# A change to a kernel

A Trainium2 kernel in raw Bass. Each change is traced through the code before it is run; then its result is given, and at the end why.

## The inputs

From the reference program:

~~~python
D_MODEL = 1024
BATCH = 1
SEQ = 512
DEPTH = 1
DEC_BATCH = 8
DEC_SEQ = 1
PAST_LEN = 2048
PAGE_SIZE = 128
N_Q_HEADS = 8
N_KV_HEADS = 2
Q_PER_KV = N_Q_HEADS // N_KV_HEADS
HEAD_DIM = 64
WINDOW = 128
Q_BLOCK = 128
N_BUCKETS = 32
MAX_DISTANCE = 128
N_DELTA_HEADS = 4
DK = 128
DV = 128
CONV_W = 4
CHUNK = 64
N_KEYS = 128
N_EXPERTS = N_KEYS * N_KEYS
PEER_HEADS = 8
PEER_KEY_DIM = 256
PEER_HALF = PEER_KEY_DIM // 2
PEER_TOPK = 16
PEER_BLOCK = 256
RMS_EPS = 1e-6
N_ADA = 6
ATTN_Q_W = N_Q_HEADS * HEAD_DIM
ATTN_KV_W = N_KV_HEADS * HEAD_DIM
DELTA_QK_W = N_DELTA_HEADS * DK
DELTA_V_W = N_DELTA_HEADS * DV
CONV_DIM = 2 * DELTA_QK_W + DELTA_V_W
IN_WIDTHS = (ATTN_Q_W, ATTN_KV_W, ATTN_KV_W, CONV_DIM, N_DELTA_HEADS, N_DELTA_HEADS, DELTA_V_W, D_MODEL, D_MODEL)
IN_W = sum(IN_WIDTHS)
kernel_name = 'hybrid_swa_gdn_peer_step'
~~~

The reference program's inputs, by name, type and shape:

~~~text
x_prompt: float32 [1, 512, 1024]
x_sample: float32 [8, 1, 1024]
cache_swa_k: float32 [1, 8, 128, 2, 64]
cache_swa_v: float32 [1, 8, 128, 2, 64]
state_conv: float32 [1, 8, 3, 1536]
state_delta: float32 [1, 8, 4, 128, 128]
c_prompt: float32 [1, 1024]
c_sample: float32 [8, 1024]
rel_bias: float32 [32, 8]
w_ada: float32 [1, 1024, 6144]
b_ada: float32 [1, 6144]
g_pre_mix: float32 [1, 1024]
g_post_mix: float32 [1, 1024]
g_pre_ffn: float32 [1, 1024]
g_post_ffn: float32 [1, 1024]
w_in: float32 [1, 1024, 4872]
attn_sinks: float32 [1, 8]
w_conv: float32 [1, 4, 1536]
a_log: float32 [1, 4]
dt_bias: float32 [1, 4]
delta_norm: float32 [1, 128]
w_att_out: float32 [1, 512, 1024]
w_delta_out: float32 [1, 512, 1024]
w_out: float32 [1, 1024, 1024]
w_query: float32 [1, 1024, 2048]
sub_keys: float32 [1, 2, 128, 128]
expert_u: float32 [1, 16384, 1024]
expert_v: float32 [1, 16384, 1024]
~~~

## The kernel

This version passes the check below. Parts that the changes do not touch are left out, as marked.

~~~python
from contextlib import ExitStack
from collections import namedtuple
import numpy as np
import concourse.bass as bass
from concourse import mybir
ALU = mybir.AluOpType
ACT = mybir.ActivationFunctionType
AX = mybir.AxisListType
F32 = mybir.dt.float32
U32 = mybir.dt.uint32
P = 128
D = 1024
KT = D // P
SEQ = 512
NT = SEQ // P
NB = 8
# ... lines 17 to 19 left out
HQ, HD = 8, 64
HG = 4
DH = 4
# ... lines 23 to 25 left out
PH = 8
TOPK = 16
NKEY = 128
SLOTS = 7
NQ = 4
# ... lines 31 to 36 left out
SCORES_AT = [1, 4, 7, 10]
def front_order():
    later = iter(range(B_ADA1, B_ADA1 + B_ADA2))
    order = [("ada", m) for m in range(B_ADA1)] + [("ada", next(later)) for _ in range(EARLY)]
    for m, block in enumerate([("q", m) for m in range(B_Q)] + [("c", m) for m in range(B_CONV)]):
        order += [block] + [("ada", next(later)) for _ in range(BEHIND[m])]
# ... lines 43 to 50 stand in the diff
CHUNK = 4
class Steps:
    def __init__(self, eng, own):
        self.eng, self.own, self.n = eng, own, {}
    def __call__(self, ins, sem=None):
        sem = self.own if sem is None else sem
# ... lines 57 to 59 left out
class Ring:
    def __init__(self, eng, banks, full, free):
        self.eng, self.banks, self.full, self.free, self.n = eng, banks, full, free, 0
    def to_fill(self):
        if self.n >= len(self.banks):
            self.eng.wait_ge(self.free, self.n - len(self.banks) + 1)
        self.n += 1
        return self.banks[(self.n - 1) % len(self.banks)]
    def to_read(self):
        self.eng.wait_ge(self.full, self.n + 1)
        self.n += 1
        return self.banks[(self.n - 1) % len(self.banks)]
def build(nc, I, O):
    with ExitStack() as ctx:
        def sb(name, shape, dt=F32):
            return ctx.enter_context(nc.sbuf_tensor(name, shape, dt))
        def sem(name):
            return ctx.enter_context(nc.semaphore(name))
        consts = sb("consts", [P, C_W])
        cols = sb("cols", [P, K_W])
        onehot = sb("onehot", [33, 384])
        relx = sb("relx", [33, HQ])
        rels = sb("rels", [33, NB * HQ])
# ... lines 83 to 93 stand in the diff
        def at(lo, *shape):
            v = arena[:, lo:lo + int(np.prod(shape))]
            if len(shape) == 2:
                v = v.rearrange("p (a b) -> p a b", b=shape[1])
            if len(shape) == 3:
                v = v.rearrange("p (a b c) -> p a b c", b=shape[1], c=shape[2])
            return v
        x_t = at(X0, NT + 1, D)
        hT = at(HT0, KT, TOK)
        wplace = [at(WB0 + D * i, D) for i in range(4)] + [at(E0 + 2408, D)] + [at(R0 + D * i, D) for i in range(4)]
        brow1, brow2 = at(GA0 + 2 * D, 2 * D)[0:1], at(GB0, 4 * D)[0:NCOND]
        grow, mrow1, mrow2 = at(KV0, 4 * D)[0:NCOND], at(Z0, 2 * D)[0:NCOND], at(X0, 4 * D)[0:NCOND]
        ct = at(CT0, CT_N, TOK)
        qT = at(QT0, 4, TOK)
        zT = at(Z0, DH, TOK)
        gaT, gb0, gbL = at(GA0, KT, TOK), at(GB0, KT, P), at(GB0, KT, TOK - P)
# ... lines 110 to 112 left out
        bias = at(R0, HQ, 256)
        wnat = at(Z0, KT, NAT_W)
# ... lines 115 to 130 left out
        E1, E2 = at(GB0 + 1024, 2, 512), at(GB0 + 2048, 2, 512)
        strips = at(E0 + 3880, 2, 512)
        kqs = at(E0 + D + 416, 2, 32)
        vd, sdv = at(E0, NB, P)[0:NB], [at(E0 + D + 32 * i, 32) for i in range(13)]
        sgx = at(E0 + D + 96, 64)
        kn8, vn8 = at(E0 + 3880, 512)[0:NB], at(E0 + 3880 + 512, 512)[0:NB]
        wfirst = [at(R0 + 2048 * i, KT, 256) for i in range(3)]
# ... lines 138 to 144 stand in the diff
        qry0 = at(X0 + D, 2 * PH, P)
        qryL = [at(GA0, PH, TOK - P), at(HT0, PH, TOK - P)]
        ring = [at(CT0 + 2 * D * i, 2 * D) for i in range(5)] + [at(E0, 2 * D), at(R0 + 6144, 2 * D)]
        sc = at(R0 + 4096, 2 * PH * NKEY)
        rep = [at(R0 + D * j, D) for j in range(NQ)]
        h2sb = at(GB0, D)
        E4g = at(E0 + 2 * D, 2, 4 * NQ * 32)
# ... lines 152 to 159 left out
        qs = at(X1 + 536, 2, PH * NB)
# ... lines 161 to 163 left out
        S = consts[:, C_LE:C_LE + 256].rearrange("p (a j m) -> p a j m", a=2, j=NQ)
        egs = consts[:, C_ONE:C_ONE + 64].rearrange("p (a c) -> p a c", a=2)
        cur = consts[:, C_ONE + 64:C_ONE + 96].bitcast(U32).rearrange("p (a c) -> p a c", a=2)
        scs = at(GB0 + D, 2, NKEY)
        def sm(lo, n):
            return small[:, lo:lo + n]
        ssx, rstd, eps, eps128 = sm(0, 8), sm(8, 8), sm(16, 1), sm(17, 1)
# ... lines 171 to 179 left out
        dot = sm(270, 8).rearrange("p (a j) -> p a j", j=NQ)
        gel = sm(278, 8).rearrange("p (a j) -> p a j", j=NQ)
        svv = sm(318, 32)
        parts4 = sm(206, 6)
        dbank = [ctx.enter_context(nc.psum_tensor(f"dbank{i}", [P, 512], F32)) for i in range(4)]
        abank = [ctx.enter_context(nc.psum_tensor(f"abank{i}", [P, 512], F32)) for i in range(2)]
        fsum = [ctx.enter_context(nc.psum_tensor(f"fsum{i}", [P, 512], F32)) for i in range(2)]
        def sums_of(t):
            return fsum if ORDER.index(t) % 2 == 0 else dbank[0:2]
        names = """first_sc kqs_ready strips_ready masks_in mod_full dring_full dring_free aring_full aring_free w_used consts_in cols_in cT_in x_in wnat_in bias_in
# ... lines 190 to 194 left out
            g2_in sg2_in mx_ready mr_ready fs_ready fr_ready h2_ready h2T_ready qry_ready  sc_ready scs_ready best_ready gexp_ready eg_ready
            egs_ready cur_ready E4g_ready rep_ready h2sb_ready dots_done gelu_done diag_ready f_out y_ready
            out_small out_k out_delta out_deltas out_y dve_step act_step pool_step""".split()
        s = namedtuple("Semaphores", names)(*(sem(n) for n in names))
        w_full = [sem(f"w_full{i}") for i in range(9)]
        ring_in = [sem(f"ring_in{i}") for i in range(SLOTS)]
        ring_used = [sem(f"ring_used{i}") for i in range(SLOTS)]
        ROWS = [P] * NT + [NB]
# ... lines 203 to 211 stand in the diff
        def last_tick(i):
            return i == len(TICKS) - 1 or TICKS[i + 1][1] != TICKS[i][1]
        def ended(i, behind):
            if 0 <= i - behind < len(TICKS) and last_tick(i - behind):
                return TICKS[i - behind][1]
# ... lines 217 to 219 left out
        def replicated(i):
            for t in range(NT - 1):
                b = max(n for n, x in enumerate(TICKS) if x[1] == t)
                if i in (b - 3, b - 2, b + 1, b + 2):
                    return t + 1, (b - 3, b - 2, b + 1, b + 2).index(i)
            return None
        def unit_of(t, h):
            return UNITS.index((t, h))
        def rows(t):
            return slice(0, P if t < NT else NB)
# ... lines 230 to 232 left out
        FIRST_AT = {GATE_FROM - 1 + 2 * m: PH + m for m in range(PH)}
# ... lines 234 to 236 left out
        QUERY = {(47 + 2 * m if m < 8 else 64 + 3 * (m - 8)): m for m in range(2 * PH)}
# ... lines 238 to 250 left out
        def pieces(u, t, k):
            if u + 2 >= len(UNITS):
# ... lines 253 to 260 left out
        def exp_at(u, t, k):
            if u + 1 == LATE and k == 1:
                return LATE
            if u + 2 < len(UNITS) and u + 2 != LATE and k == (3 if t == NT else 6 if u + 1 == LATE else 4):
                return u + 2
            return None
        def select_at(u, k):
            return u + 1 < len(UNITS) and k == (2 if u + 1 == LATE else 0)
        MEANS = []
        for i in range(64):
            for e, n in mixes_at(i):
                if e == 3:
                    MEANS.append(("n", n))
            if i in NORMAL:
                MEANS.append(("x", NORMAL[i]))
        def mean_at(kind, n):
            return 3 + MEANS.index((kind, n))
# ... lines 278 to 283 left out
        STREAM = (list(range(N_QRY + 8)) + [n for m in range(PH) for n in (N_QRY + 8 + m, front_order().index(("b", m)))]
                  + list(range(N_QRY, N_QRY + B_QRY)))
        USED = (list(range(N_OD)) + [N_QRY + 5 + m for m in range(B_OD)] + [N_OD + 1 + m for m in range(8)]
                + list(range(N_QRY + 9, N_AGAIN + B_QRY + 1)))
# ... lines 288 to 291 left out
        def _(pool):
            step = Steps(pool, s.pool_step)
            def row(lo, n, times=NCOND):
                return bass.AP(tensor=I["rows"].tensor, offset=lo, ap=[[0, times], [1, n]])
            pool.dma_start(cT[:, :, :], I["cT"]).then_inc(s.cT_in, 16)
            pool.dma_start(x_t[:, 0:NT, :], I["x"].rearrange("(t p) d -> p t d", p=P)).then_inc(s.x_in, 16)
            pool.dma_start(x_t[0:NB, NT, :], I["xs"]).then_inc(s.x_in, 16)
            pool.dma_start(consts[:, 0:C_LVL], I["consts"][:, 0:C_LVL]).then_inc(s.consts_in, 16)
# ... lines 300 to 302 left out
            pool.dma_start(consts[:, C_LVL:C_W], I["consts"][:, C_LVL:C_W]).then_inc(s.masks_in, 16)
            pool.dma_start(onehot[:, :], I["onehot"]).then_inc(s.masks_in, 16)
            pool.dma_start(cols[:, :], I["cols"]).then_inc(s.cols_in, 16)
            pool.dma_start(relx[0:32, :], I["rel"]).then_inc(s.cols_in, 16)
            pool.dma_start(cst, I["cst"]).then_inc(s.cst_in, 16)
# ... lines 308 to 310 left out
            pool.dma_start(wnat, I["wnat"]).then_inc(s.wnat_in, 16)
            pool.dma_start(skt[:, :, :], I["skt"]).then_inc(s.skt_in, 16)
            pool.wait_ge(s.ext_ready, 1)
            pool.dma_start(I["skew"][:, 0:ROLLS, :], bext[:, :].unsqueeze(1).to_broadcast([HQ, ROLLS, 384])).then_inc(s.ext_out, 16)
# ... lines 315 to 319 left out
            for c0, cache, win, last in ((0, "kc", "ks", "kp"), (P, "vc", "vs", "vp")):
                pool.dma_start(O[win][:, 0:WIN - 1, :], I[cache][:, 1:WIN, :]).then_inc(s.out_k, 16)
                pool.dma_start(O[win][:, WIN - 1, :], nat[0:NB, NT, c0:c0 + P]).then_inc(s.out_k, 16)
                pool.dma_start(O[last], nat[:, NT - 1, c0:c0 + P]).then_inc(s.out_small, 16)
            pool.wait_ge(s.conv_out, CT_N)
            pool.dma_start(O["convp"], cpo[:, :, :]).then_inc(s.out_small, 16)
            pool.dma_start(O["convs"], cso).then_inc(s.out_small, 16)
            pool.wait_ge(s.out_k, 64)
            pool.dma_start(keyc, O["ks"].rearrange("b w c -> w b c")).then_inc(s.keyc_in, 16)
            pool.dma_start(valc, O["vs"].rearrange("b w c -> w b c")).then_inc(s.valc_in, 16)
            pool.wait_ge(s.mrows_ready, 8)
            pool.dma_start(I["mod"], mrow2).then_inc(s.mod_out, 16)
            pool.wait_ge(s.mod_out, 16)
            pool.dma_start(sdel, I["sdel"]).then_inc(s.sdel_in, 16)
            pool.wait_ge(s.sd_ready, 1)
            pool.dma_start(O["deltas"], sdel).then_inc(s.out_deltas, 16)
            n = 0
            for i, (u, t, h, k) in enumerate(TICKS):
# ... lines 338 to 346 left out
                for j, kk in slots(t, k):
                    if n >= SLOTS:
                        pool.wait_ge(ring_used[n % SLOTS], n // SLOTS)
                    c = 4 * j + kk if t < NT else 4 * kk + j
                    pool.indirect_dma_start(ring[n % SLOTS], None, I["euv"],
                                            bass.IndirectOffsetOnAxis(cur[:, u % 2, c:c + 1], 0)).then_inc(ring_in[n % SLOTS], 16)
# ... lines 353 to 356 left out
        def _(act):
            step = Steps(act, s.act_step)
            aring = Ring(act, abank, s.aring_full, s.aring_free)
            A = act.activation
# ... lines 361 to 435 left out
            for m in range(2 * DH):
                if m >= 2:
                    act.wait_ge(s.l2_done, m - 1)
                for lo, hi in PARTS:
                    empty(rnb[:, m % 2, lo:hi], slice(0, hi - lo), func=ACT.Sqrt,
                          bias=eps128 if m < DH else eps, scale=float(P) if m < DH else 1.0)
# ... lines 442 to 463 left out
            for ch in range(NT):
                if ch == 2:
                    b = aring.to_read()
                    step(A(attT[:, :, SEQ:TOK], b[:, 0:32].rearrange("p (b g) -> p g b", g=HG), ACT.Copy), s.aring_free)
# ... lines 468 to 475 left out
            for lv in range(1, 7):
# ... lines 477 to 479 left out
                if lv == 1:
                    b = aring.to_read()
                    step(A(sdv[0], b[:, 0:32], ACT.Exp))
                    step(A(sdv[1], b[:, 32:64], ACT.Copy), s.aring_free)
# ... lines 484 to 487 left out
                if lv == 3:
                    empty(sdv[2], slice(0, 32), func=ACT.Sqrt, bias=eps, scale=1.0 / P)
                    act.sem_inc(s.sa_ready, 1)
            def mixed(t, e):
                if t < NT:
                    empty(h2_all[t][:, e * 256:(e + 1) * 256], slice(0, 256))
                else:
                    b = aring.to_read()
                    for j in range(4):
                        c0 = e * 256 + 64 * j
                        step(A(h2_all[NT][0:NB, c0:c0 + 64], b[32 * j:32 * j + NB, 0:64], ACT.Copy), s.act_step if j < 3 else s.aring_free)
                act.sem_inc(s.mx_ready, 1)
            def means(t, src, junk_):
                r = rows(t)
                step(A(junk_[r, :], src[r, :], ACT.Square, accum_out=ssx[r, t:t + 1]))
                step(A(rstd[r, t:t + 1], ssx[r, t:t + 1], ACT.Sqrt, bias=eps[r, :], scale=1.0 / D), s.mr_ready)
# ... lines 504 to 509 left out
            def root_o(ch):
                act.wait_ge(s.o_ready, ch + 1)
                step(A(rms4, rms4, ACT.Sqrt, bias=eps, scale=1.0 / P), s.orms_ready)
# ... lines 513 to 518 left out
            def part_squares(src, lo, hi, n):
                step(A(t2[:, lo:hi], src[:, lo:hi], ACT.Square, accum_out=parts4[:, n:n + 1]))
            def added(n, before):
                step(A(parts4[:, n:n + 1], parts4[:, n:n + 1], ACT.Identity, bias=before, scale=1.0 / D))
            def root_of(n, before):
                step(A(rstd[:, 0:1], parts4[:, n:n + 1], ACT.Sqrt, bias=before, scale=1.0 / D), s.mr_ready)
            for e in range(4):
                mixed(0, e)
                part_squares(h2_all[0], 256 * e, 256 * e + 256, e)
                if e < 3:
                    added(e, parts4[:, e - 1:e] if e else eps)
                if e == 2:
                    new_values()
            root_of(3, parts4[:, 2:3])
            act.wait_ge(s.xs_ready, 1)
            part_squares(x_t[:, 0, :], 0, 512, 4)
            added(4, eps)
            act.wait_ge(s.xs_ready, 2)
            part_squares(x_t[:, 0, :], 512, D, 5)
            root_of(5, parts4[:, 4:5])
            carried_query()
            root_o(2)
            def root_f(t):
                r = rows(t)
                act.wait_ge(s.fs_ready, ORDER.index(t) + 1)
                step(A(rstd[r, 7:8], ssx[r, 7:8], ACT.Sqrt, bias=eps[r, :], scale=1.0 / D), s.fr_ready)
            def summed(t, n):
                r, f = rows(t), sums_of(t)
# ... lines 547 to 557 stand in the diff
                else:
                    for g in range(2):
                        empty(h2T[t > 0][:, 4 * g:4 * g + 4, max(t - 1, 0) * P:max(t, 1) * P])
                act.sem_inc(s.h2T_ready, 1)
            def first_query(m):
                empty(qry0[:, m, :], slice(0, P))
                act.sem_inc(s.qry_ready, 1)
            def query(m):
                b = aring.to_read()
                step(A(qryL[m // PH][:, m % PH, :], b[:, 0:TOK - P], ACT.Copy))
                step(A(qs[:, m % 2, NB * (m // 2):NB * (m // 2) + NB], b[:, SEQ - P:TOK - P], ACT.Copy), s.aring_free)
# ... lines 569 to 574 left out
            def best_exp(u):
                r = slice(0, P if UNITS[u][0] < NT else PH * NB)
                act.wait_ge(s.best_ready, u + 1)
                A(gexp[r, :], best[r, :], ACT.Exp, bias=nbest[r, :], accum_out=gsum[r, :]).then_inc(s.gexp_ready, 1)
            def select(u):
                if u >= 2:
                    act.wait_ge(s.cur_ready, u - 1)
                    act.wait_ge(s.E4g_ready, u - 1)
                wide = 32 if UNITS[u][0] < NT else 16
                empty(egs[:, u % 2, 0:wide], slice(0, wide))
# ... lines 585 to 589 left out
            def woven(i):
# ... lines 591 to 595 left out
                if OD_FROM <= i < OD_FROM + KT:
                    empty(gbL[:, i - OD_FROM, :], slice(0, TOK - P))
                if i in GATE_AT:
                    if GATE_AT[i] >= 2:
                        act.wait_ge(s.merged_ready, GATE_AT[i] - 1)
                    empty(gate_b[:, GATE_AT[i] % 2, :], slice(0, TOK - P), func=ACT.Sigmoid)
# ... lines 602 to 604 left out
                for e, n in mixes_at(i):
                    mixed(LATER[n], e)
                    if e == 3:
                        means(LATER[n], h2_all[LATER[n]], at(GB0 + 2 * D, D))
                if i in NORMAL:
                    act.wait_ge(s.xs_ready, NORMAL[i] + 3)
                    means(LATER[NORMAL[i]], x_t[:, LATER[NORMAL[i]], :], at(GB0 + 2 * D, D) if NORMAL[i] < 2 else at(GA0, D))
# ... lines 612 to 621 left out
                if t == 1 and h == 7 and k == 4:
                    empty(scs[0:PH * NB, :, :], slice(0, 2 * NKEY), slice(0, PH * NB))
# ... lines 624 to 626 left out
            for m in range(8):
# ... lines 628 to 630 left out
                if m == 1:
                    empty(sc[:, 0:256], slice(0, 256))
                    act.sem_inc(s.first_sc, 1)
                if m == 3:
                    empty(sc[:, 256:512], slice(0, 256))
# ... lines 636 to 641 left out
            for j in range(NQ):
# ... lines 643 to 646 left out
            for i, (u, t, h, k) in enumerate(TICKS):
                if exp_at(u, t, k) is not None:
                    best_exp(exp_at(u, t, k))
                if k == 0:
                    act.wait_ge(s.E4g_ready, u + 1)
                for j, kk in slots(t, k):
                    q, place = n // NQ, n % NQ
                    act.wait_ge(s.dots_done, n + 1)
# ... lines 655 to 665 stand in the diff
                    select(u + 1)
                if ended(i, 1) is not None:
# ... lines 668 to 675 stand in the diff
            aring = Ring(pe, abank, s.aring_full, s.aring_free)
            stream = [0]
            def mm(out, lhsT, rhs, first=True, last=True):
                return pe.matmul(out, lhsT, rhs, start=first, stop=last)
            def weights():
                n = USED.index(stream[0])
# ... lines 682 to 687 left out
            def project(x, parts=PARTS):
                w = weights()
                for i, (lo, hi) in enumerate(parts):
                    b = aring.to_fill()
# ... lines 692 to 695 left out
                    last.then_inc(s.aring_full, 1)
            mod_at, mod_bank = [0], [None]
            def modulation(blocks):
                for _ in range(blocks):
                    at_, half = divmod(mod_at[0] % (4 * CHUNK), 2)
                    if mod_at[0] % (4 * CHUNK) == 0:
                        mod_bank[0] = fsum[mod_at[0] // (4 * CHUNK) - 1] if mod_at[0] else dring.to_fill()
                    mod_at[0] += 1
                    w = weights().rearrange("p k m -> p (k m)")
                    for j in range(CHUNK):
                        last = pe.matmul(mod_bank[0][32 * j:32 * j + NCOND, half * 256:half * 256 + 256], cT[:, at_, :],
                                         w[:, j * 256:(j + 1) * 256], start=at_ == 0 and half == 0,
                                         stop=at_ == KT - 1 and half == 1, skip_group_check=True)
                        if j == 0:
                            block_before_used(last)
                    if at_ == KT - 1 and half == 1:
                        if mod_at[0] == B_ADA1:
                            pe.wait_ge(s.consts_in, 16)
                            pe.wait_ge(s.rows_in, 32)
                            for j in range(CHUNK):
                                last = pe.matmul(mod_bank[0][32 * j:32 * j + NCOND, :], consts[0:1, C_ONE:C_ONE + NCOND],
                                                 brow1[0:1, 512 * j:512 * j + 512], start=False, stop=True, skip_group_check=True)
                        last.then_inc(s.dring_full if mod_at[0] == B_ADA1 else s.mod_full, 1)
            def turned_in(ring_, full, k):
                b = ring_.to_fill()
                for t in range(NT):
                    last = pe.transpose(b[:, t * P:(t + 1) * P], x_t[:, t, k * P:(k + 1) * P], ident)
# ... lines 723 to 726 left out
            for k in (1, 3):
                turned_in(aring, s.aring_full, k)
# ... lines 729 to 731 left out
            for k in range(2 * KT):
                last = pe.transpose(b[:, NCOND * k:NCOND * (k + 1)], mrow1[:, k * P:(k + 1) * P], consts[0:NCOND, 0:NCOND])
            last.then_inc(s.dring_full, 1)
            for k in (0, 2, 5, 4, 7, 6):
                if k % 2:
                    turned_in(aring, s.aring_full, k)
# ... lines 738 to 740 left out
            for k in range(KT):
                last = pe.transpose(b[:, k * NB:(k + 1) * NB], x_t[0:NB, NT, k * P:(k + 1) * P], consts[0:NB, 0:NB])
# ... lines 743 to 745 left out
            b = aring.to_fill()
            mm(b[0:HQ, 0:384], relx[:, :], onehot[:, :]).then_inc(s.aring_full, 1)
# ... lines 748 to 753 left out
            for t in range(NT + 1):
# ... lines 755 to 757 left out
                last.then_inc(s.aring_full, 1)
# ... lines 759 to 770 left out
            def probabilities(blk):
                parts = heads_and_halves(blk)
                pe.wait_ge(s.prob_ready, blk + 1)
                for i in range(len(parts) // 4):
# ... lines 775 to 777 left out
                    last.then_inc(s.aring_full, 1)
            def values_weighed(blk):
# ... lines 780 to 786 left out
                last.then_inc(s.aring_full, 1)
            for m in range(CT_N):
                project(hT)
                if m == 0:
# ... lines 791 to 794 left out
                    last.then_inc(s.aring_full, 1)
# ... lines 796 to 811 left out
            for m in range(2 * DH):
                pe.wait_ge(s.sq_ready, m + 1)
                for lo, hi in PARTS:
                    b = aring.to_fill()
                    mm(b[:, 0:hi - lo], ones, sqb[:, m % 2, lo:hi]).then_inc(s.aring_full, 1)
# ... lines 817 to 828 left out
            def decays(ch):
                here = slice(ch * P, (ch + 1) * P)
                pe.wait_ge(s.mg_ready, ch + 1)
                b = aring.to_fill()
                mm(b[:, :], le, mgt[:, ch % 2, :]).then_inc(s.aring_full, 1)
# ... lines 834 to 836 left out
                last.then_inc(s.aring_full, 1)
# ... lines 838 to 850 left out
            last.then_inc(s.aring_full, 1)
# ... lines 852 to 875 left out
            pe.transpose(b[:, 0:64], prob[0:64, 0, 0:P], consts[0:64, 0:64]).then_inc(s.dring_full, 1)
# ... lines 877 to 886 left out
            last.then_inc(s.aring_full, 1)
# ... lines 888 to 913 left out
            for lv in range(1, 7):
                for ch in range(NT):
# ... lines 916 to 921 left out
                    last.then_inc(s.aring_full, 1)
                if lv == 1:
                    pe.wait_ge(s.sg_ready, 1)
                    b = aring.to_fill()
                    mm(b[:, 0:64], consts[0:NB, C_ONE:C_ONE + P], sgx[0:NB, :]).then_inc(s.aring_full, 1)
                    pe.wait_ge(s.sdel_in, 16)
                    pe.wait_ge(s.kqs_ready, 1)
                    for pair in range(2):
# ... lines 930 to 937 left out
                        last.then_inc(s.aring_full, 1)
# ... lines 939 to 946 left out
                if lv == 3:
# ... lines 948 to 954 left out
                    mm(b[:, 0:32], ones, sdv[10]).then_inc(s.aring_full, 1)
# ... lines 956 to 981 left out
            def first_deltas(half):
                if half == 0:
                    pe.wait_ge(s.od_done, 1)
                for m in (2 * half, 2 * half + 1):
# ... lines 986 to 989 left out
                    for c in range(2):
                        for k in range(4):
                            c0 = P * (2 * (m % 2) + c)
# ... lines 993 to 1000 left out
            def other_deltas(c):
# ... lines 1002 to 1008 left out
                last.then_inc(s.aring_full, 1)
            def mix(t, e):
# ... lines 1011 to 1024 left out
                last.then_inc(s.aring_full, 1)
            def state_products(ch):
                here = slice(ch * P, (ch + 1) * P)
# ... lines 1028 to 1060 left out
            def turned(t):
                if t:
                    pe.wait_ge(s.h2_ready, LATER.index(t) + 3)
                if t == NT:
# ... lines 1065 to 1067 left out
                    last.then_inc(s.aring_full, 1)
# ... lines 1069 to 1077 left out
            def scores(t, g):
                pe.wait_ge(s.qry_ready, 4 * g + 4 + (2 * PH if t else 0))
# ... lines 1080 to 1084 left out
                last.then_inc(s.aring_full, 1)
            def first_scores(half):
# ... lines 1087 to 1090 left out
                last.then_inc(s.aring_full, 1)
            def select(u):
                pe.wait_ge(s.eg_ready, u + 1)
                b = aring.to_fill()
                if UNITS[u][0] < NT:
                    for j in range(NQ):
                        for k in range(4):
                            last = pe.matmul(b[32 * k:32 * k + 32, 8 * j:8 * j + 8], ident[:, 32 * j:32 * j + 32], pick[:, :, 4 * k:4 * k + 4],
                                             start=True, stop=True, skip_group_check=True)
                else:
                    for k in range(2):
                        last = pe.matmul(b[64 * k:64 * k + 64, 0:16], consts[0:64, 0:64], pick[0:64, :, 8 * k:8 * k + 8],
                                         start=True, stop=True, skip_group_check=True)
                last.then_inc(s.aring_full, 1)
            def replicate(t, j):
                for g in range(2):
                    b = aring.to_fill()
                    for k in range(4):
                        last = pe.matmul(b[32 * k:32 * k + 32, :], ident[:, 32 * j:32 * j + 32], h2_all[t][:, g * 512:(g + 1) * 512],
                                         start=True, stop=True, skip_group_check=True)
                    last.then_inc(s.aring_full, 1)
            def woven(i):
# ... lines 1113 to 1134 left out
                if t == 1 and h == 5 and k == 2:
                    for g in range(2):
                        b = aring.to_fill()
                        mm(b[:, :], consts[0:NB, C_8P:C_8P + P], h2_all[NT][0:NB, g * 512:(g + 1) * 512]).then_inc(s.aring_full, 1)
                if t == 1 and h == 7 and k == 4:
                    pe.wait_ge(s.qry_ready, 4 * PH)
                    b = aring.to_fill()
                    for e in range(2):
                        last = mm(b[0:PH * NB, e * P:(e + 1) * P], qs[:, e, :], skt[:, e, :])
                    last.then_inc(s.aring_full, 1)
# ... lines 1145 to 1161 left out
            for j in range(NQ):
                replicate(0, j)
            outputs(NT - 1)
            n = 0
            for i, (u, t, h, k) in enumerate(TICKS):
                if first_tick(i) and ORDER.index(t) >= 2:
                    pe.wait_ge(s.f_out, ORDER.index(t) - 1)
# ... lines 1169 to 1188 stand in the diff
                if PLACE[n] in PLACE[:n]:
                    sp.wait_ge(s.w_used, USED[n - 1 - PLACE[:n][::-1].index(PLACE[n])] + 1)
                fetch(n)
            def fetch(n):
                sp.dma_start(wplace[PLACE[n]], I["wstream"][STREAM[n]]).then_inc(w_full[PLACE[n]], 16)
            def first_quarter(e):
                sp.dma_start(wfirst[e % 3], I["wout"][e]).then_inc((s.wfirst_in0, s.wfirst_in1, s.wfirst_in2)[e % 3], 16)
            def later_quarter(e):
                sp.dma_start(wlater[e % 2], I["wout"][e]).then_inc((s.wlater_in0, s.wlater_in1)[e % 2], 16)
            for n in range(N_QRY):
                load(n)
            sp.wait_ge(s.wt_ready, NT * 7)
            for e in range(3):
                first_quarter(e)
            sp.wait_ge(s.mg_ready, NT)
            sp.wait_ge(s.E_ready, NT)
            sp.dma_start(x_t[:, 0, :], I["x"][0:P, :]).then_inc(s.xr0_in, 16)
            sp.wait_ge(s.sd_ready, 1)
            for i, v in enumerate(v_first):
                sp.dma_start(v, bass.AP(tensor=I["mod"].tensor, offset=i * D, ap=[[0, P], [1, D]])).then_inc(s.mod_in, 16)
            sp.wait_ge(s.mx_ready, 1)
            first_quarter(3)
            sp.wait_ge(s.mx_ready, 4)
            for n in range(N_QRY, N_AGAIN):
                load(n)
            sp.wait_ge(s.w_used, USED[N_AGAIN - 3] + 1)
            later_quarter(0)
            sp.wait_ge(s.S_ready, NT)
            sp.dma_start(O["deltap"], delta[:, :]).then_inc(s.out_delta, 16)
            sp.wait_ge(s.merged_ready, KT)
            for i, v in enumerate((s_g1, s_s2, s_a2)):
                sp.dma_start(v, I["mod"][1:NCOND, i * D:(i + 1) * D]).then_inc(s.smod_in, 16)
            sp.wait_ge(s.sc_ready, 4)
            later_quarter(1)
            sp.wait_ge(s.out_deltas, 16)
            sp.dma_start(x_t[:, 1:NT, :], I["x"][P:SEQ, :].rearrange("(t p) d -> p t d", p=P)).then_inc(s.xr_in, 16)
            sp.dma_start(x_t[0:NB, NT, :], I["xs"]).then_inc(s.xr_in, 16)
            for e in range(2):
                sp.wait_ge(s.mx_ready, 4 + NT * (e + 1))
                later_quarter(2 + e)
                if e == 0:
                    for i, v in enumerate(v_later):
                        sp.dma_start(v, bass.AP(tensor=I["mod"].tensor, offset=i * D, ap=[[0, P], [1, D]])).then_inc(s.mod_in_later, 16)
            for e in range(2):
                sp.wait_ge(s.mx_ready, 4 + NT * (e + 3))
                for m in range(2):
                    fetch(N_AGAIN + 2 * e + m)
            sp.wait_ge(s.h2_ready, 3)
            sp.dma_start(v_g2, bass.AP(tensor=I["mod"].tensor, offset=3 * D, ap=[[0, P], [1, D]])).then_inc(s.g2_in, 16)
            for n in range(N_AGAIN + 4, N_AGAIN + B_QRY):
                load(n)
# ... lines 1240 to 1250 stand in the diff
            step = Steps(dve, s.dve_step)
            dring = Ring(dve, dbank, s.dring_full, s.dring_free)
            TT, TS, STT, TTR = dve.tensor_tensor, dve.tensor_scalar, dve.scalar_tensor_tensor, dve.tensor_tensor_reduce
            copy, recip = dve.tensor_copy, dve.reciprocal
            def bc(v, axis, n):
                shape = list(v.shape)
                shape.insert(axis, n)
                return v.unsqueeze(axis).to_broadcast(shape)
# ... lines 1259 to 1261 left out
            step(dve.memset(eps, EPS))
# ... lines 1263 to 1266 left out
            for t in range(NT + 1):
                r = slice(0, ROWS[t])
                step(TTR(junk[r, :], x_t[r, t, :], x_t[r, t, :], 1.0, 0.0, ALU.mult, ALU.add, ssx[r, t:t + 1]), s.ss_ready)
            for t in range(NT + 1):
                dve.wait_ge(s.rms_ready, t + 1)
                step(recip(rstd[0:ROWS[t], t:t + 1], rstd[0:ROWS[t], t:t + 1]), s.rstd_ready)
            mod_bank = [None]
            def modulation(c):
                v, half = c // 2, slice(512 * c, 512 * (c + 1))
# ... lines 1276 to 1280 left out
                if j == 0:
                    dve.wait_ge(s.mod_full, c // CHUNK)
                    mod_bank[0] = fsum[c // CHUNK - 1]
                made = TT(out, mod_bank[0][32 * j:32 * j + NCOND, :], bias_, ALU.add)
# ... lines 1285 to 1287 left out
                else:
                    g = grow[:, gain * D + 512 * (c % 2):gain * D + 512 * (c % 2) + 512]
                    step(STT(out, out, 1.0 if v in (1, 4) else 0.0, g, ALU.add, ALU.mult), done)
            dve.wait_ge(s.rows_in, 32)
            b = dring.to_read()
            for j in range(2):
                half = slice(512 * j, 512 * j + 512)
                made = STT(mrow1[:, D + 512 * j:D + 512 * j + 512], b[32 * (2 + j):32 * (2 + j) + NCOND, :], 1.0, grow[:, half], ALU.add, ALU.mult)
# ... lines 1296 to 1301 left out
            b = dring.to_read()
            step(copy(adaT[:, :, :], b[:, 0:2 * KT * NCOND].rearrange("p (k c) -> p k c", c=NCOND)), s.dring_free)
            dve.sem_inc(s.ada_ready, 1)
            dve.wait_ge(s.cols_in, 32)
            step(copy(rels[:, :].rearrange("p (b h) -> p b h", h=HQ), bc(relx[:, :], 1, NB)), s.rels_ready)
            for k in range(0, KT, 2):
                b = dring.to_read()
                step(TS(hT[:, k, 0:SEQ], b[:, :], adaT[:, KT + k, 0:1], adaT[:, k, 0:1], ALU.mult, ALU.add), s.dring_free)
                dve.sem_inc(s.hT_ready, 1)
            b = dring.to_read()
            step(TT(hT[:, :, SEQ:TOK], three(b[:, 0:KT * NB], NB), adaT[:, KT:2 * KT, 1:9], ALU.mult), s.dring_free)
            step(TT(hT[:, :, SEQ:TOK], hT[:, :, SEQ:TOK], adaT[:, 0:KT, 1:9], ALU.add), s.hT_ready)
            def logits(blk):
# ... lines 1315 to 1319 left out
                for i in range(HQ // 2):
                    b = dring.to_read()
                    step(STT(prob[:, 2 * i:2 * i + 2, lo:256], three(b[:, :], 256)[:, :, lo:256], HD ** -0.5,
                             bias[:, 2 * i:2 * i + 2, lo:256], ALU.mult, ALU.add), s.dring_free)
# ... lines 1324 to 1457 left out
            def state_answers():
                dve.wait_ge(s.sa_ready, 1)
                for pair in range(2):
                    here = slice(16 * pair, 16 * pair + 16)
# ... lines 1462 to 1524 left out
            def gated(ch):
                here = slice(ch * P, (ch + 1) * P)
# ... lines 1527 to 1645 left out
            def search(u, piece):
                t, h = UNITS[u]
                r = slice(0, P if t < NT else PH * NB)
# ... lines 1649 to 1662 left out
                if piece == 2:
                    after(0, 1)
                    did("c", TT(three(cand[r, :], TOPK), bc(sv[r, 0, :], 2, TOPK), bc(sv[r, 1, :], 1, TOPK), ALU.add))
# ... lines 1666 to 1676 left out
                if piece == 4:
                    after(0)
                    did(0, TT(hit[r].rearrange("p a k i -> p (a k) i"), bc(pf[r].rearrange("p a k -> p (a k)"), 2, TOPK),
                              bc(consts[r, C_IOTA:C_IOTA + TOPK], 1, 2 * TOPK), ALU.is_equal))
                    after(0)
                    did(0, TT(hit[r], hit[r], bc(sif[r], 2, TOPK), ALU.mult))
                    dve.wait_ge(s.gexp_ready, u + 1)
                    did(1, recip(gsum[r, :], gsum[r, :]))
                    after(0)
                    did(0, dve.tensor_reduce(ee[r], hit[r], AX.X, ALU.add))
# ... lines 1687 to 1689 left out
                    did(0, STT(pick[r, 0, :], ee[r, 0, :], float(NKEY), ee[r, 1, :], ALU.mult, ALU.add))
                    after(0, 1)
                    TS(pick[r, 1, :], gexp[r, :], gsum[r, 0:1], None, ALU.mult).then_inc(s.eg_ready, 1)
            def gate_pattern(u):
                dve.wait_ge(s.egs_ready, u + 1)
                if u >= 2:
                    dve.wait_ge(s.diag_ready, 2 * [x[0] for x in TICKS].index(u - 1))
                if UNITS[u][0] < NT:
                    g_ = egs[:, u % 2, :].rearrange("p (j e k) -> p j e k", e=2, k=4)[:, :, 1, :]
# ... lines 1699 to 1722 stand in the diff
                if i in NORMAL:
                    if NORMAL[i] == 0:
                        dve.wait_ge(s.xr_in, 32)
                        dve.wait_ge(s.smod_in, 48)
                        dve.wait_ge(s.mod_in_later, 48)
# ... lines 1728 to 1741 left out
            for i, (u, t, h, k) in enumerate(TICKS):
                if t == NT and k == 0:
                    dve.wait_ge(s.h2sb_ready, 1)
                for j, kk in slots(t, k):
                    if t < NT and h == 0 and kk == 0:
                        dve.wait_ge(s.rep_ready, 8 * t + 2 * j + 2)
                    if n >= 2 * NQ:
                        dve.wait_ge(s.gelu_done, n - 2 * NQ + 1)
                    dve.wait_ge(ring_in[n % SLOTS], 16 * (n // SLOTS + 1))
                    uh = ring[n % SLOTS][:, 0:D]
                    TTR(uh, uh, rep[j] if t < NT else h2sb, 1.0, 0.0, ALU.mult, ALU.add,
                        dot[:, n // NQ % 2, n % NQ:n % NQ + 1]).then_inc(s.dots_done, 1)
                    n += 1
                if ended(i, 2) is not None:
                    square_sum(ended(i, 2))
                for unit, piece in pieces(u, t, k):
                    search(unit, piece)
                if k == (5 if t < NT else 2) and u + 1 < len(UNITS):
                    gate_pattern(u + 1)
# ... lines 1761 to 1768 stand in the diff
    w_in, w_ada = a["w_in"][0], a["w_ada"][0]
    aq, ak, av, conv, dec, bb, z, g_a, g_b = np.split(w_in, np.cumsum([512, 128, 128, 1536, 4, 4, 512, 1024]), axis=1)
    pair = [h * HD + i for g in range(HG) for h in (g, g + HG) for i in range(HD)]
    ada = w_ada.reshape(KT, P, 3, CHUNK, 2, 256).transpose(2, 0, 4, 1, 3, 5).reshape(-1, P, KT, P)
    halves = lambda w: w.reshape(4, P, 4, 2, P).transpose(2, 1, 3, 0, 4).reshape(4, P, KT, P)
# ... lines 1774 to 1783 left out
    return {
# ... lines 1785 to 1789 left out
        "rows": f(np.concatenate([a["b_ada"][0], a["g_pre_mix"][0], a["g_post_mix"][0], a["g_pre_ffn"][0], a["g_post_ffn"][0]]))[None],
# ... lines 1791 to 1795 left out
    }
def constants():
    r, c = np.arange(P)[:, None], np.arange(P)[None, :]
    out = [r == c, r <= c, r > c, np.ones((P, P))]
    for lv in range(7):
# ... lines 1801 to 1807 stand in the diff
    for i in range(384):
        d = 255 - i
        if 0 <= d < WIN:
            big = 16 + int(np.log(np.float32(max(d, 1)) / np.float32(16)) / np.float32(np.log(8.0)) * np.float32(16))
            onehot[d if d < 16 else min(big, 31), i] = 1.0
        else:
            onehot[32, i] = 1.0
    return {"consts": np.concatenate([np.asarray(o, np.float32) for o in out], axis=1), "onehot": onehot}
OUTS = {"yp": (SEQ, D), "ys": (NB, D), "kp": (WIN, P), "vp": (WIN, P), "convp": (P, CT_N, 3), "deltap": (P, 512),
        "ks": (NB, WIN, P), "vs": (NB, WIN, P), "convs": (P, CT_N, NB, 3), "deltas": (P, DH, NB, P)}
def kernel(**inputs):
# ... lines 1819 to 1823 left out
    ins = {k: nc.dram_tensor("in_" + k, v.shape, F32, kind="ExternalInput").ap() for k, v in arrays.items()}
    ins["skew"] = nc.dram_tensor("skew", (HQ, P, 384), F32, kind="Internal").ap()
    ins["mod"] = nc.dram_tensor("mod", (NCOND, 4 * D), F32, kind="Internal").ap()
# ... lines 1827 to 1831 left out
    return (o["yp"].reshape(1, SEQ, D), o["ys"].reshape(NB, 1, D), win(o["kp"]), win(o["vp"]),
# ... lines 1833 to 1837 left out
~~~

## The check

Each version is built for the chip and then run in the instruction-level simulator with its race detector on. The run must end, and the outputs must be finite and agree with the reference within bounds. A version can fail by a data race, a semaphore race, a deadlock, NaN or inf, wrong values, a read of memory that it has not written, or a refusal by the build. The simulator fills memory that was never written with NaN and refuses most reads of bytes that still belong to an earlier tile. The race detector takes semaphore waits and drains, with what follows from them, as order. Queue order serves between TensorE's matmuls and transposes, except in the row-tile case below; on another engine it does not order a compute instruction's write after an earlier compute instruction's read, whatever the distance. It also counts as data races, when nothing orders them, two engines on one PSUM bank and 32-partition quadrant, reads included; two matmuls from different row tiles of one tiling mode into one bank and quadrant; and two Pool instructions in which different Q7 cores both read or both write the same 16 partitions, the cores being counted from each operand's start partition. A wait on an engine's compute instruction covers its earlier compute instructions. Most reads of SBUF or PSUM bytes last written under another tensor's name are refused, padding included.

## Change 1, to the kernel above

~~~diff
--- before.py
+++ after.py
@@ -43,8 +43,8 @@
     for m, block in enumerate(GATES):
         order += [("ada", next(later)) for _ in range(AHEAD[m - 1] if 1 <= m <= len(AHEAD) else 0)] + [block]
     return order
-C_ID, C_LE, C_GT, C_ONE, C_LVL, C_IOTA, C_P8, C_8P, C_E4 = 0, 128, 256, 384, 512, 1408, 1424, 1432, 1560
-C_W = 1592
+C_ID, C_LE, C_GT, C_ONE, C_LVL, C_IOTA, C_P8, C_8P, C_E4 = 0, 128, 256, 384, 512, 1408, 1424, 1456, 1584
+C_W = 1616
 K_CONV, K_DN, K_SINK, K_ALOG, K_DT, K_SINKS = 0, 48, 49, 57, 61, 65
 K_W = 66
 NCOND = 1 + NB
@@ -83,11 +83,11 @@
         skt = sb("skt", [P, 2, NKEY])
         cT = sb("cT", [P, KT, NCOND])
         adaT = sb("adaT", [P, 2 * KT, NCOND])
-        small = sb("small", [P, 360])
+        small = sb("small", [P, 352])
         bext = sb("bext", [HQ, 384])
         delta = sb("delta", [P, 512])
         cpo = sb("cpo", [P, CT_N, 3])
-        arena = sb("arena", [P, 49320])
+        arena = sb("arena", [P, 49304])
         ident, le, gt, ones = (consts[:, c:c + P] for c in (C_ID, C_LE, C_GT, C_ONE))
         X0, HT0, WB0, CT0, KV0, QT0, Z0, GA0, GB0, R0, E0 = (
             0, 5120, 9280, 13376, 19616, 23712, 25792, 27872, 32032, 36192, 44384)
@@ -138,7 +138,8 @@
         wlater = [at(WB0 + 2048 * i, KT, 256) for i in range(2)]
         v_first, v_later = ([at(lo + D * i, D) for i in range(3)] for lo in (E0, HT0))
         s_g1, s_s2, s_a2 = at(Z0, D)[0:NB], at(GB0, D)[0:NB], at(GB0 + D, D)[0:NB]
-        v_g2, s_g2 = at(Z0, D), at(HT0 + 3136, D)[0:NB]
+        v_g2 = at(Z0, D)
+        xq, gq, fq, sq = at(HT0 + 3136, 256), at(HT0 + 3392, 256), at(GB0 + 2 * D, 256), at(GB0 + 2 * D + 256, 256)
         h2_all = [at(GB0 + 3136, D), at(HT0 + 3136, D), at(QT0, D), at(Z0 + D, D), at(QT0 + D, D)]
         t1 = h2_all[0]
         h2T = [at(X0 + 3 * D, KT, P), at(GB0, KT, TOK - P)]
@@ -203,9 +204,9 @@
         COL = [t * P for t in range(NT)] + [SEQ]
         def tcols(t):
             return slice(COL[t], COL[t] + ROWS[t])
-        UNITS = [(t, h) for t in range(NT - 1) for h in range(PH)] + [(NT, 0)] + [(NT - 1, h) for h in range(PH)]
+        UNITS = [(t, h) for t in range(NT) for h in range(PH)] + [(NT, 0)]
         TICKS = [(u, t, h, k) for u, (t, h) in enumerate(UNITS) for k in range(8 if t < NT else 4)]
-        ORDER = [0, 1, 2, NT, NT - 1]
+        ORDER = list(range(NT + 1))
         LATER = [NT, 1, 2, 3]
         def first_tick(i):
             return i == 0 or TICKS[i - 1][1] != TICKS[i][1]
@@ -547,11 +548,8 @@
                 act.wait_ge(s.y_ready, ORDER.index(t))
                 act.wait_ge(ring_used[(n - 1) % SLOTS], (n - 1) // SLOTS + 1)
                 step(A(t1[r, 0:512], f[0][r, :], ACT.Copy))
-                if t < NT:
-                    step(A(t1[0:64, 512:D], f[1][64:P, :], ACT.Copy))
-                    step(A(t1[64:P, 512:D], f[1][0:64, :], ACT.Copy), s.f_out)
-                else:
-                    step(A(t1[r, 512:D], f[1][r, :], ACT.Copy), s.f_out)
+                step(A(t1[0:64, 512:D], f[1][64:P, :], ACT.Copy))
+                step(A(t1[64:P, 512:D], f[1][0:64, :], ACT.Copy), s.f_out)
             def turned(t):
                 if t == NT:
                     empty(h2T[1][:, :, SEQ - P:], slice(0, KT * NB))
@@ -655,11 +653,8 @@
                     step(A(gel[:, q % 2, place:place + 1], dot[:, q % 2, place:place + 1], ACT.Gelu), s.gelu_done)
                     if q >= 2:
                         act.wait_ge(ring_used[(n - 8) % SLOTS], (n - 8) // SLOTS + 1)
-                    if t < NT:
-                        c0, wide = 32 * (NQ * j + kk), 32
-                    else:
-                        c0, wide = NB * (NQ * kk + j), NB
-                    A(S[:, q % 2, place, 0:wide], E4g[:, u % 2, c0:c0 + wide], ACT.Copy, scale=gel[:, q % 2, place:place + 1]).then_inc(s.diag_ready, 1)
+                    c0 = 32 * (NQ * j + kk if t < NT else NQ * kk + j)
+                    A(S[:, q % 2, place, :], E4g[:, u % 2, c0:c0 + 32], ACT.Copy, scale=gel[:, q % 2, place:place + 1]).then_inc(s.diag_ready, 1)
                     n += 1
                 woven(i - 1)
                 if select_at(u, k):
@@ -668,8 +663,16 @@
                     summed(ended(i, 1), n - 2)
                 if ended(i, 3) is not None:
                     root_f(ended(i, 3))
-            summed(NT - 1, n)
-            root_f(NT - 1)
+            step(A(parts4[:, 4:5], parts4[:, 0:1], ACT.Sqrt))
+            act.wait_ge(ring_used[(n - 1) % SLOTS], (n - 1) // SLOTS + 1)
+            act.wait_ge(s.fr_ready, NT)
+            act.wait_ge(s.y_ready, NT)
+            A(sq, fsum[0][:, 0:256], ACT.Square, accum_out=ssx[:, 7:8]).then_inc(s.fs_ready, 1)
+            b = aring.to_read()
+            A(rstd[:, 7:8], b[:, 0:1], ACT.Sqrt, bias=eps, scale=1.0 / D).then_inc(s.fr_ready, 1)
+            act.wait_ge(s.y_ready, NT + 1)
+            for e in (2, 3):
+                act.dma_start(O["ys"][:, 256 * e:256 * e + 256], fq[32 * e:32 * e + NB, :]).then_inc(s.out_y, 16)
         @block.tensor
         def _(pe):
             dring = Ring(pe, dbank, s.dring_full, s.dring_free)
@@ -1169,20 +1172,29 @@
                 out = sums_of(t)
                 for j, kk in slots(t, k):
                     pe.wait_ge(s.diag_ready, n + 1)
-                    for e in range(2):
-                        v = ring[n % SLOTS][:, D + 512 * e:D + 512 * e + 512]
-                        if t < NT:
+                    weighed = S[:, n // NQ % 2, n % NQ, :]
+                    if t < NT:
+                        for e in range(2):
+                            v = ring[n % SLOTS][:, D + 512 * e:D + 512 * e + 512]
                             to = 32 * ((j + 2 * e) % NQ)
-                            last = pe.matmul(out[e][to:to + 32, :], S[:, n // NQ % 2, n % NQ, :], v,
+                            last = pe.matmul(out[e][to:to + 32, :], weighed, v,
                                              start=h == 0 and kk == 0, stop=h == PH - 1 and kk == 3, skip_group_check=True)
-                        else:
-                            last = pe.matmul(out[e][0:NB, :], S[:, n // NQ % 2, n % NQ, 0:NB], v,
+                    else:
+                        for e in range(4):
+                            v = ring[n % SLOTS][:, D + 256 * e:D + 256 * e + 256]
+                            last = pe.matmul(out[0][32 * e:32 * e + 32, 0:256], weighed, v,
                                              start=kk == 0 and j == 0, stop=kk == 1 and j == NQ - 1, skip_group_check=True)
                     last.then_inc(ring_used[n % SLOTS], 1)
                     n += 1
                 if select_at(u, k):
                     select(u + 1)
                 woven(i)
+            pe.wait_ge(s.fs_ready, NT + 1)
+            b = aring.to_fill()
+            for e in range(4):
+                last = pe.matmul(b[32 * e:32 * e + 32, 0:1], consts[:, C_E4:C_E4 + 32], ssx[:, 7:8],
+                                 start=True, stop=True, skip_group_check=True)
+            last.then_inc(s.aring_full, 1)
         @block.sync
         def _(sp):
             def load(n):
@@ -1240,11 +1252,17 @@
             for n, t in enumerate(ORDER):
                 if n == 1:
                     sp.wait_ge(s.rep_ready, 16)
-                    sp.dma_start(s_g2, I["mod"][1:NCOND, 3 * D:4 * D]).then_inc(s.sg2_in, 16)
+                    for e in range(4):
+                        here = slice(256 * e, 256 * e + 256)
+                        sp.dma_start(gq[32 * e:32 * e + NB, :], I["mod"][1:NCOND, 3 * D + 256 * e:3 * D + 256 * e + 256]).then_inc(s.sg2_in, 16)
+                        sp.dma_start(xq[32 * e:32 * e + NB, :], x_t[0:NB, NT, here]).then_inc(s.sg2_in, 16)
                 sp.wait_ge(s.y_ready, n + 1)
-                out = O["yp"][t * P:(t + 1) * P, :] if t < NT else O["ys"]
-                sp.dma_start(out, x_t[rows(t), t, :]).then_inc(s.out_y, 16)
-            sp.wait_ge(s.out_y, 16 * (NT + 1))
+                if t < NT:
+                    sp.dma_start(O["yp"][t * P:(t + 1) * P, :], x_t[:, t, :]).then_inc(s.out_y, 16)
+                else:
+                    for e in (0, 1):
+                        sp.dma_start(O["ys"][:, 256 * e:256 * e + 256], fq[32 * e:32 * e + NB, :]).then_inc(s.out_y, 16)
+            sp.wait_ge(s.out_y, 16 * (NT + 4))
             sp.wait_ge(s.out_delta, 16)
         @block.vector
         def _(dve):
@@ -1699,24 +1717,26 @@
                     TT(E4g[:, u % 2, :].rearrange("p (j k m) -> p j k m", k=4, m=32), bc(g_, 3, 32),
                        bc(bc(consts[:, C_E4:C_E4 + 32], 1, 4), 1, 4), ALU.mult).then_inc(s.E4g_ready, 1)
                 else:
-                    TT(E4g[:, u % 2, 0:64].rearrange("p (k m) -> p k m", m=NB), bc(egs[:, u % 2, 8:16], 2, NB),
-                       bc(consts[:, C_P8:C_P8 + NB], 1, 8), ALU.mult).then_inc(s.E4g_ready, 1)
+                    TT(E4g[:, u % 2, 0:256].rearrange("p (k m) -> p k m", m=32), bc(egs[:, u % 2, 8:16], 2, 32),
+                       bc(consts[:, C_P8:C_P8 + 32], 1, 8), ALU.mult).then_inc(s.E4g_ready, 1)
             def square_sum(t):
                 r = rows(t)
                 dve.wait_ge(s.f_out, ORDER.index(t) + 1)
                 TTR(t2[r, :], t1[r, :], t1[r, :], 1.0, 0.0, ALU.mult, ALU.add, ssx[r, 7:8]).then_inc(s.fs_ready, 1)
                 dve.wait_ge(s.fs_ready, ORDER.index(t) + 1)
             def finish(t):
-                r = rows(t)
-                if t == NT:
-                    dve.wait_ge(s.sg2_in, 16)
-                else:
-                    dve.wait_ge(s.g2_in, 16)
-                g2 = v_g2[r, :] if t < NT else s_g2
-                dve.wait_ge(s.fr_ready, ORDER.index(t) + 1)
-                step(recip(rstd[r, 7:8], rstd[r, 7:8]))
-                step(STT(t1[r, :], t1[r, :], rstd[r, 7:8], g2, ALU.mult, ALU.mult))
-                TT(x_t[r, t, :], x_t[r, t, :], t1[r, :], ALU.add).then_inc(s.y_ready, 1)
+                dve.wait_ge(s.g2_in, 16)
+                dve.wait_ge(s.fr_ready, t + 1)
+                step(recip(rstd[:, 7:8], rstd[:, 7:8]))
+                step(STT(t1, t1, rstd[:, 7:8], v_g2, ALU.mult, ALU.mult))
+                TT(x_t[:, t, :], x_t[:, t, :], t1, ALU.add).then_inc(s.y_ready, 1)
+            def finish_samples(n):
+                dve.wait_ge(s.sg2_in, 8 * 16)
+                dve.wait_ge(ring_used[(n - 1) % SLOTS], (n - 1) // SLOTS + 1)
+                step(TT(fq, fsum[0][:, 0:256], gq, ALU.mult))
+                dve.wait_ge(s.fr_ready, NT + 1)
+                step(recip(rstd[:, 7:8], rstd[:, 7:8]))
+                STT(fq, fq, rstd[:, 7:8], xq, ALU.mult, ALU.add).then_inc(s.y_ready, 1)
             def woven(i):
                 if i - 2 in GATE_AT:
                     other_gate(GATE_AT[i - 2])
@@ -1761,8 +1781,7 @@
                 if ended(i, 4) is not None:
                     finish(ended(i, 4))
                 woven(i)
-            square_sum(NT - 1)
-            finish(NT - 1)
+            finish_samples(n)
 def layout(a):
     f = lambda v: np.ascontiguousarray(v, dtype=np.float32)
     blocks = lambda w: w.reshape(KT, P, -1, P).transpose(2, 1, 0, 3)
@@ -1801,7 +1820,7 @@
         m = 1 << lv
         out.append((r // (2 * m) == c // (2 * m)) & (r % (2 * m) >= m) & (c % (2 * m) < m))
     out.append(np.broadcast_to(np.arange(TOPK), (P, TOPK)))
-    out.append(r % NB == c[:, 0:NB])
+    out.append(r % NB == c[:, 0:32])
     out.append((c % NB == r) & (r < NB))
     out.append(r % 32 == c[:, 0:32])
     onehot = np.zeros((33, 384), np.float32)
~~~

### Trace

1. The diff, hunk by hunk.
 - Constants: `C_8P` 1432→1456, `C_E4` 1560→1584, `C_W` 1592→1616.
 - `small` 360→352 and `arena` 49320→49304 columns.
 - `s_g2` goes. `xq`, `gq` (at HT0+3136 and HT0+3392) and `fq`, `sq` (at GB0+2048 and GB0+2304) arrive, each 256 wide.
 - `UNITS` and `ORDER` put the sample tile `NT` last.
 - `summed` handles only t < NT.
 - ACT's diag copy is 32 wide for every tile.
 - ACT tail: a dummy Sqrt, a Square of `fsum[0]` into `sq` and `ssx[:, 7:8]`, a Sqrt from an aring bank, and two output DMAs.
 - PE: the sample products become four 256-column pieces in `fsum[0]`, followed by a partition-sum matmul.
 - SP: eight loads on `sg2_in`, sample outputs in pieces, final `out_y` of 16*(NT+4).
 - DVE: a wider sample `E4g`, a simpler `finish`, the new `finish_samples`, and the tail call.
 - `constants()`: the modulo-8 block widens to 32 columns.

2. Constant layout. Seven level blocks end at 512+896=1408 and iota ends at 1424. The widened block ends at 1424+32=1456, the 128-wide block at 1584, and the last 32 columns at 1616. These are exactly the new offsets. `consts` gains 24 columns while `small` and `arena` lose 8+16=24, so the total is unchanged.

3. Does anything printed overrun the smaller tensors? `svv = sm(318, 32)` ends at 350, under 352. `strips` ends at E0+3880+1024 = 49288, under 49304. Other views of both tensors are in lines left out.

4. Order of tiles. Units 0..31 are t=0..3 with 8 ticks each and unit 32 is the sample tile with 4, so ticks run 0..259; each tick has two slots. `sums_of(3)` is index 3, hence `dbank[0:2]`; `sums_of(NT)` is index 4, hence `fsum`. Before tile 3, PE waits `f_out` ≥ 2 (tile 1 evacuated from dbank); before the samples it waits `f_out` ≥ 3 (tile 2 evacuated from fsum). The last tick of t=3 is 255. ACT runs `summed(3, ...)` at tick 256, DVE `square_sum(3)` at 257, ACT `root_f(3)` at 258, DVE `finish(3)` at 259. All four fit in the loop, which explains the removed trailing calls. `LATE`, most of `pieces` and the score schedule are in lines left out.

5. Sample gates. `E4g[:, 0, 0:256]` is viewed [128, 8, 32], and both broadcast operands have that shape. Columns m ≥ 8 multiply a zero. `c0 = 32*(NQ*kk + j)` reaches 224, so reads end at 256. Reuse of slot 0 after unit 30: `gate_pattern(32)` waits `diag_ready` ≥ 2*248 = 496, which covers every copy of unit 30.

6. Sample products. For e=0..3, `out[0][32*e:32*e+32, 0:256]` takes a [128, 32] stationary operand and 256 moving columns. Could the four `start` flags wipe each other? The Trainium skill's PSUM page says a first matmul clears its bank only over the quadrants it writes, and each piece has its own quadrant. All 32 rows of each quadrant are written, with zeros past the eighth. All four use the full contraction height, so no different row tiles meet in that bank.

7. Unloaded rows of `gq` and `xq`. DMA writes only rows 32e..32e+7. The other rows hold the arena's earlier `h2_all[1]` data, which was read by `replicate(1, j)` and so was written there. Those rows are never output. The loads start after `rep_ready` ≥ 16, when all replications of tile 1 have been evacuated. Eight loads of 16 give the 128 that DVE awaits.

8. Tail order, engine by engine. ACT:
 - `act.wait_ge(ring_used[(n - 1) % SLOTS], ...)`: the last product is done.
 - `act.wait_ge(s.fr_ready, NT)`: 4, its own roots.
 - `act.wait_ge(s.y_ready, NT)`: 4, DVE's `finish(3)`.
 - `A(sq, fsum[0][:, 0:256], ACT.Square, ...)`, raising `fs_ready` to 5.

 DVE, after `finish(3)` raises `y_ready` to 4:
 - `dve.wait_ge(s.sg2_in, 8 * 16)`.
 - `dve.wait_ge(ring_used[(n - 1) % SLOTS], ...)`: the same last product.
 - `step(TT(fq, fsum[0][:, 0:256], gq, ALU.mult))`.
 - only then `dve.wait_ge(s.fr_ready, NT + 1)`.

9. Is ACT's Square ordered with DVE's product? Both read `fsum[0]`, columns 0:256, all 128 partitions: one bank, all four quadrants. For ACT before DVE, DVE would need a wait that proves the Square done, such as one on `fs_ready` 5 or `fr_ready` 5, before its `TT`. Its `fr_ready` wait of NT+1 comes after the `TT`, and the last `fr_ready` it has seen is 4, in `finish(3)`, which ACT raised before the Square. For DVE before ACT, ACT would need a signal raised by or after the `TT`. Its latest wait before the Square is `y_ready` 4, raised before the `TT`; the next on `y_ready`, 5, follows the Square. The `ring_used` waits order both readers after PE, not against each other. Nothing orders the pair.

10. Does it matter that both are reads? The check counts two engines on one bank and quadrant, reads included. The Trainium skill says the same of silicon: a ScalarE read against a VectorE read of one bank and quadrant raises PSUM_COLLISION, whatever the columns. After `finish(3)` both engines are released by the same matmul and the same DVE instruction, so the accesses are also likely to be close in time.

11. Remaining tail. `ssx[:, 7:8]` is rewritten after `fr_ready` 4 covers `root_f(3)`'s read; `rstd[:, 7:8]` after `y_ready` 4 covers `finish(3)`. PE waits `fs_ready` 5, being four from `square_sum` plus one from ACT, and sums rows equal modulo 32 into each quadrant of an aring bank; ACT reads it after `aring_full`. The chain PE, ACT, DVE has no cycle. `out_y` receives 4 tile stores, two SP pieces and two ACT pieces: 8*16, equal to 16*(NT+4). The dummy Sqrt touches `parts4`, last written by printed early code; whether another name shares those columns lies in lines left out.

12. Weighing. The sample arithmetic, offsets and counts hold in the printed lines. The fault is ACT's `Square` and DVE's `TT` on `fsum[0]`, unordered on every schedule and in one bank and all quadrants. The forecast is a PSUM bank conflict reported as a data race; finite results would otherwise be expected.

Verdict before the run: it fails with a data race (chance of passing: 5 in 100).

### Result

The version failed with a data race.

~~~text
PsumBankConflict: PSUM bank conflict (core 0): Activation READ(fsum0) and the earlier DVE READ(fsum0) both use PSUM bank 6, partitions 0-31, and nothing orders them: the earlier instruction is DVE instruction #2511 and engine Activation is only synchronized with DVE instructions through #2510.
Prior Instruction I-17111 : DVE TensorTensor wait:S[ring_used1]>=75 out=[dt.float32@arena_set+34080:[[49304, 128], [1, 256]]] in=[dt.float32@fsum0_set:[[512, 128], [1, 256]], dt.float32@arena_set+8512:[[49304, 128], [1, 256]]] op=AluOpType.mult  update:S[dve_step]++1
Current Instruction I-6622 : ACT Activation wait:S[y_ready]>=4 out=[dt.float32@arena_set+34336:[[49304, 128], [1, 256]], dt.float32@small_set+7:[[352, 128], [1, 1]]] in=[dt.float32@fsum0_set:[[512, 128], [1, 256]], 0, 1, 0] func=ActivationFunctionType.Square  update:S[fs_ready]++1
~~~

## Trying a fix

Step 9 found it: the ACT Square behind `y_ready` 4 and the DVE product behind `ring_used1` 75 both read `fsum0`, bank 6, unordered. A repair can put one reader behind the other; `fs_ready` 5, raised by the Square, already exists for DVE to await.

~~~diff
--- before.py
+++ after.py
@@ -1734,4 +1734,5 @@
                 dve.wait_ge(s.sg2_in, 8 * 16)
                 dve.wait_ge(ring_used[(n - 1) % SLOTS], (n - 1) // SLOTS + 1)
+                dve.wait_ge(s.fs_ready, NT + 1)
                 step(TT(fq, fsum[0][:, 0:256], gq, ALU.mult))
                 dve.wait_ge(s.fr_ready, NT + 1)
~~~

`fs_ready` reaches 5 only with the Square's completion, four increments being `square_sum`'s, so DVE reads the bank after ACT has left it. The Square needs `y_ready` 4, which DVE raised earlier, so no cycle arises. Lower waits on `fs_ready` precede that increment through `y_ready` 4. The partition-sum matmul uses another bank. The main remaining risk is a fault in the last few instructions, hidden until now. Chance of passing: 90 in 100.

The patched version passed the check.

The run confirms that the added wait orders the two readers and that no further fault shows in the tail; the patched version was not run on a chip. The patch cures the fault. It gives up only the freedom of ACT's Square and DVE's product to run in either order or together, which was itself the conflict. The `ring_used` wait left before it is now redundant. Holding the Square behind a signal from the `TT` would be another place to mend.

## Why change 1 failed

The deciding rule is in the check: two engines on one bank and quadrant conflict, reads included. The Trainium skill's PSUM page agrees: a ScalarE read overlapping a VectorE read raises `PSUM_COLLISION` and mostly returns wrong data, so a chip is exposed too (not run). Before the change only ACT read the sums, in `summed`; DVE's `square_sum` read the copy `t1` after `f_out`.

The trace in hindsight. Steps 9 and 10 decided it: the first looked for an order in both directions and found none, and the second supplied the rule for two reads.

The wait of 75 on `ring_used1` fits 260 ticks of two slots: n = 520, 519 mod 7 = 1, 519 // 7 + 1 = 75.

Steps 3, 4 and 11 left doubts to unprinted lines (other views of `small` and `arena`, the unit schedule, sharing with `parts4`). The patched version keeps all of these and passes, so they do not fail the check there. Step 4's two slots per tick also rested on the unprinted `slots`.

To carry over. When two engines access the same PSUM bank and 32-partition quadrant, even only to read, look for a wait, or a chain of waits, that orders one after the other. A wait that both make on the producing matmul puts each after the matmul, but does not order the two against each other.
